# A change to a kernel

A Trainium2 kernel in raw Bass. Each change is traced through the code before it is run; then its result is given, and at the end why.

## The inputs

From the reference program:

~~~python
D_MODEL = 1024
BATCH = 1
SEQ = 256
DEPTH = 2
CHUNK = 64
HEAD_DIM = 64
SWA_HEADS = 8
SWA_KV_HEADS = 2
SWA_WINDOW = 128
WINDOW_CHUNKS = SWA_WINDOW // CHUNK
NUM_BUCKETS = 32
MAX_DISTANCE = 128
GLA_HEADS = 4
GLA_DK = 64
GLA_DV = 128
GLA_GATE_RANK = 16
GLA_GATE_TAU = 16.0
CONV_CH = 512
CONV_K = 3
BRANCH_WIDTH = 512
N_BRANCH = 3
MEM_LEN = 256
X_HEADS = 4
X_HEAD_DIM = D_MODEL // X_HEADS
DENSE_FF = 2816
N_EXPERTS = 8
TOP_K = 2
EXPERT_FF = 3584
MOE_BLOCK = 128
N_DENSE = (DEPTH + 1) // 2
N_MOE = DEPTH // 2
LN_EPS = 1e-5
DEEPNORM_ALPHA = (2 * DEPTH) ** 0.25
DEEPNORM_BETA = (8 * DEPTH) ** -0.25
IN_SPLITS = [SWA_HEADS * HEAD_DIM, SWA_KV_HEADS * HEAD_DIM, SWA_KV_HEADS * HEAD_DIM,
             GLA_HEADS * GLA_DK, GLA_HEADS * GLA_DK, GLA_HEADS * GLA_DV, GLA_HEADS * GLA_DV, GLA_GATE_RANK,
             CONV_CH, CONV_CH, CONV_CH,
             N_BRANCH * D_MODEL]
D_IN = sum(IN_SPLITS)
kernel_name = 'hybrid_gated_swa_gla_conv_moe_deepnorm'
~~~

The reference program's inputs, by name, type and shape:

~~~text
x: float32 [1, 256, 1024]
mem: float32 [1, 256, 1024]
w_in: float32 [2, 1024, 6928]
b_merge: float32 [2, 3, 1024]
attn_sink: float32 [2, 8]
rel_bias: float32 [32, 8]
w_alpha2: float32 [2, 16, 256]
b_alpha2: float32 [2, 256]
gla_gain: float32 [2, 512]
conv_w: float32 [2, 3, 512]
w_branch: float32 [2, 3, 512, 1024]
w_out: float32 [2, 1024, 1024]
ln1_g: float32 [2, 1024]
ln1_b: float32 [2, 1024]
w_xq: float32 [2, 1024, 1024]
w_xkv: float32 [2, 1024, 2048]
w_xo: float32 [2, 1024, 1024]
ln2_g: float32 [2, 1024]
ln2_b: float32 [2, 1024]
w_ff_gu: float32 [1, 1024, 5632]
w_ff_d: float32 [1, 2816, 1024]
w_router: float32 [1, 1024, 8]
b_router: float32 [1, 8]
w_e_gu: float32 [1, 8, 1024, 7168]
w_e_d: float32 [1, 8, 3584, 1024]
ln3_g: float32 [2, 1024]
ln3_b: float32 [2, 1024]
~~~

## The kernel

This version passes the check below. Parts that the changes do not touch are left out, as marked.

~~~python
from contextlib import ExitStack
import concourse.bass as bass
from concourse import mybir
F32 = mybir.dt.float32
F32R = mybir.dt.float32r
I32 = mybir.dt.int32
U32 = mybir.dt.uint32
ALU = mybir.AluOpType
ACT = mybir.ActivationFunctionType
AX = mybir.AxisListType
P = 128
DEPTH = 2
T = 256
TT = T // P
D = 1024
KD = D // P
CHUNK = 64
NC = T // CHUNK
BUCKETS = 32
SWA_HEADS = 8
PAIRS = 4
RANK = 16
BRANCH = 512
KB = BRANCH // P
FF = 2816
EXPERTS = 8
# ... lines 27 to 30 left out
REL = 192
UNIT = 2048
RAW = 6
SPLIT = 3
C_Q, C_K, C_V, C_BQ, C_BK, C_BV, C_BR, C_LR, C_CB, C_CC, C_CH, C_G = (
# ... lines 36 to 42 left out
class Plan:
    def __init__(self):
# ... lines 45 to 47 left out
        self.bank = {}
        self.before = {}
# ... lines 50 to 55 stand in the diff
            if banks is None:
# ... lines 57 to 62 left out
        self.bank[key] = got
    def unit(self, key, floats=UNIT, n=1, ring=0, banks=None):
        self.unit_no[key] = len(self.units)
        self.units.append((key, floats))
# ... lines 67 to 73 stand in the diff
        self.take(key, n, ring, banks)
# ... lines 75 to 83 stand in the diff
        p.unit((l, "bk"))
# ... lines 85 to 111 left out
        for half in range(2):
            for b in range(3):
                p.unit((l, "gate", half, b, 0))
# ... lines 115 to 128 stand in the diff
        p.unit((l, "xq", 2))
# ... lines 130 to 140 left out
        p.step((l, "xo", 3))
# ... lines 142 to 148 stand in the diff
                p.unit((l, "fu", n))
            for n in range(FF // 256):
                last = n == FF // 256 - 1
                p.unit((l, "fd", n), n=0)
                if n == 0:
                    p.take((l, "ffn"), 4, 4)
# ... lines 155 to 161 stand in the diff
    if not first:
# ... lines 163 to 187 left out
def hybrid_layers(nc, t, scratch, out):
    dense = plan_dense()
# ... lines 190 to 195 left out
    U0 = len(dense.units)
    S0 = route.steps
    ctx = ExitStack()
    with ctx:
        KIB = 1024
        base = (nc.sbuf_base + 63) // 64 * 64
        def at(name, shape, dt, off):
            return nc.alloc_sbuf_tensor_at(name, shape, dt, offset=base + int(off))
        def sem(name):
            return ctx.enter_context(nc.semaphore(name))
# ... lines 206 to 209 left out
        xT_hi = at("xT_hi", [P, KD, T], F32R, 104 * KIB)
        xT_lo = at("xT_lo", [P, KD, T], F32R, 112 * KIB)
# ... lines 212 to 217 stand in the diff
        cu = at("cu", [P, KB, T + 8], F32, A0 + 28 * KIB)
        cy = at("cy", [P, KB, T], F32, A0 + 33 * KIB)
        merged_hi = at("merged_hi", [P, KD, T], F32R, A0 + 24 * KIB)
        merged_lo = at("merged_lo", [P, KD, T], F32R, A0 + 32 * KIB)
# ... lines 222 to 224 left out
        gates = at("gates", [P, 2, 4, T], F32, A0 + 40 * KIB)
# ... lines 226 to 233 left out
        gla = at("gla", [P, TT, BRANCH], F32, A0 + 52.5 * KIB)
# ... lines 235 to 241 stand in the diff
        xprob = at("xprob", [P, 4, TT, T], F32, A0 + 48 * KIB)
# ... lines 243 to 248 stand in the diff
        hT_lo = at("hT_lo", [P, NF, T], F32R, A0 + 22 * KIB)
# ... lines 250 to 260 left out
        acc = at("acc", [P, TT, D], F32, 104 * KIB)
# ... lines 262 to 265 left out
        def small(name, shape, dt=F32):
            n = 1
            for s in shape[1:]:
                n *= s
            o = off[0]
            off[0] += (4 * n + 31) // 32 * 32
            return at(name, shape, dt, o)
        mats = small("mats", [P, 3, P])
        ident, later, earlier = (mats[:, i, :] for i in range(3))
        ones = small("ones", [P, P])
        ind = small("ind", [P, 4])
        bias = small("bias", [P, PAIRS, P])
# ... lines 278 to 284 stand in the diff
        w_rt_lo = small("w_rt_lo", [P, KD, EXPERTS], F32R)
# ... lines 286 to 290 left out
# ... lines 291 to 297 stand in the diff
# ... lines 298 to 319 left out
        onehot = at("onehot", [BUCKETS, REL], F32, A0)
        table = at("table", [BUCKETS, SWA_HEADS], F32, A0 + 1 * KIB)
        diag = at("diag", [SWA_HEADS, REL], F32, A0 + 2 * KIB)
        iota = at("iota", [P, P], F32, 118 * KIB)
        iota8 = at("iota8", [P, EXPERTS], F32, 118.5 * KIB)
        bank = [ctx.enter_context(nc.psum_tensor(f"bank{i}", [P, 512], F32)) for i in range(8)]
# ... lines 326 to 329 left out
        step_done = sem("step_done")
        drained = [sem(f"drained{i}") for i in range(8)]
# ... lines 332 to 338 stand in the diff
        gain_loaded = sem("gain_loaded")
        zeroed = sem("zeroed")
        ln_loaded = sem("ln_loaded")
# ... lines 342 to 354 left out
        yb_ready = sem("yb_ready")
        state_ready = sem("state_ready")
        y_ready = sem("y_ready")
        gate_used = sem("gate_used")
        sum_ready = sem("sum_ready")
        var_ready = sem("var_ready")
# ... lines 361 to 366 stand in the diff
# ... lines 367 to 377 left out
        router_ready = sem("router_ready")
        picked_ready = sem("picked_ready")
# ... lines 380 to 385 stand in the diff
                return unit_done, dense.unit_no[key] + 1
            return step_done, dense.step_no[key] + 1
# ... lines 388 to 432 left out
        for i, (key, _) in enumerate(dense.units):
# ... lines 434 to 437 left out
        def _(sp):
# ... lines 439 to 477 left out
            sp.wait_ge(routed, 1)
            over = sp.value_load(ovi[0:1, 0:1], min_val=0, max_val=OVER)
            with sp.If(over > 0):
                with sp.Fori(0, OVER) as m:
# ... lines 482 to 488 stand in the diff
        def _(pool):
            links = [0]
            def link(ins):
                links[0] += 1
                ins.then_inc(pool_link, 1)
# ... lines 494 to 503 stand in the diff
# ... lines 504 to 513 left out
            pool.dma_start(scratch.rearrange("(h i r) -> h i r", h=SWA_HEADS, i=CHUNK),
                           diag[:, :].unsqueeze(1).to_broadcast((SWA_HEADS, CHUNK, REL))).then_inc(bias_out, 16)
            pool.wait_ge(bias_out, 16)
            for g in range(2):
                src = bass.AP(scratch.tensor, scratch.offset + 4 * g * CHUNK * REL + CHUNK - 1,
                              [[REL - 1, CHUNK], [CHUNK * REL, PAIRS], [1, P]])
                load(bias[64 * g:64 * g + 64, :, :], src, bias_loaded)
# ... lines 521 to 560 stand in the diff
                links[0] += 1
                ins.then_inc(act_link, 1)
                act.wait_ge(act_link, links[0])
            def round_until(n):
                for u in range(split[0], min(n, U0)):
                    act.wait_ge(raw_loaded[u % RAW], raw_target[u])
                    if u >= SPLIT:
                        act.wait_ge(unit_done, u - SPLIT + 1)
                    f = dense.units[u][1]
                    act.activation(w_hi[:, u % SPLIT, 0:f], raw[:, u % RAW, 0:f], ACT.Copy).then_inc(hi_ready, 1)
                split[0] = max(split[0], n)
            def ready(key):
                round_until(dense.before[key] + SPLIT)
                act.wait_ge(*product(key))
            def done(ins, key, i=0):
# ... lines 576 to 591 stand in the diff
                    ready((l, "q", n))
                    src = pb((l, "q", n))[:, :].rearrange("p (t c i) -> p t c i", t=2, c=NC)
                    act.activation(q_bd[0:64, 2 * n:2 * n + 2, :, 0:64], src[0:64], ACT.Copy, scale=CHUNK ** -0.5)
# ... lines 595 to 600 stand in the diff
                link(act.activation(kdec[:, 0, :, :], kdec[:, 0, :, :], ACT.Exp, scale=-1.0))
                act.activation(log_a[:, :, :], kdec[:, 0, :, :], ACT.Ln, bias=1.0).then_inc(log1p_ready, 1)
# ... lines 603 to 629 left out
                for half in range(2):
                    for b in range(3):
                        n = (l * 2 + half) * 3 + b
                        if n % 6 >= 2 or l:
                            act.wait_ge(gate_used, n - 1)
                        for i in range(2):
                            key = (l, "gate", half, b, i)
                            ready(key)
                            for j in range(2):
                                tile = b * KD + 4 * half + 2 * i + j
# ... lines 640 to 651 stand in the diff
# ... lines 652 to 675 left out
# ... lines 676 to 683 stand in the diff
                        if n >= 2:
# ... lines 685 to 692 stand in the diff
            def x_hi(r, use0):
                for i in range(2):
                    act.wait_ge(step_done, r)
                    act.activation(xe_hi[:, 4 * i:4 * i + 4, :], bank[i][:, :], ACT.Copy).then_inc(drained[i], 1)
# ... lines 697 to 734 left out
            for i in range(2):
                act.activation(xe_hi[:, 4 * i:4 * i + 4, :], bank[i][:, :], ACT.Copy).then_inc(drained[i], 1)
# ... lines 737 to 740 left out
# ... lines 741 to 747 stand in the diff
            links = [0]
            def link(ins):
                links[0] += 1
                ins.then_inc(dve_link, 1)
                dve.wait_ge(dve_link, links[0])
            def rest_until(n):
                for u in range(split[0], min(n, U0)):
                    dve.wait_ge(hi_ready, u + 1)
                    f = dense.units[u][1]
# ... lines 757 to 764 stand in the diff
            def pb(key, i=0):
                return bank[dense.bank[key][i][0]]
# ... lines 767 to 812 stand in the diff
# ... lines 813 to 950 left out
                done(dve.tensor_tensor(cy[:, 2:4, :], pb(key)[:, :].rearrange("p (c t) -> p c t", c=2), cy[:, 2:4, :],
                                       ALU.mult), key)
# ... lines 953 to 959 stand in the diff
                        key = (l, "branch", half, br_no)
# ... lines 961 to 965 left out
                        if br_no == 0:
# ... lines 967 to 970 left out
                            for i in range(2):
                                b, m = dense.bank[key][i]
# ... lines 973 to 1003 stand in the diff
                    dve.tensor_reduce(xmx[:, h, :], pb(key)[:, :].rearrange("p (t m) -> p t m", t=TT), AX.X, ALU.max,
                                      negate=True).then_inc(xmax_ready, 1)
                def xattn_prob(h):
                    dve.wait_ge(xexp_ready, 4 * l + h + 1)
                    link(dve.reciprocal(xrec[:, h, :], xsum[:, h, :]))
                    dve.sem_inc(drained[dense.bank[(l, "xs", h)][0][0]], 1)
# ... lines 1010 to 1024 left out
                xattn_max(3)
# ... lines 1026 to 1038 stand in the diff
                    b, m = dense.bank[(l, "fg", n)][0]
# ... lines 1040 to 1045 left out
                    src = fprod[:, n % 2, :].rearrange("p (k t) -> p k t", k=2)
# ... lines 1047 to 1062 stand in the diff
            dve.tensor_tensor(lg[:, :, :], bank[4][:, 0:TT * EXPERTS].rearrange("p (t e) -> p t e", t=TT),
                              b_rt[:, :].unsqueeze(1).to_broadcast((P, TT, EXPERTS)), ALU.add).then_inc(drained[4], 1)
# ... lines 1065 to 1175 left out
            with dve.If(over > 0):
                with dve.Fori(0, OVER) as m:
# ... lines 1178 to 1185 stand in the diff
                pe.matmul(dst, l_hi, r_hi, start=first, stop=False)
# ... lines 1187 to 1192 left out
            def begin(key):
# ... lines 1194 to 1196 left out
                hi, lo = weights(key)
# ... lines 1198 to 1219 stand in the diff
            def begin_step(key):
                await_banks(pe, dense.bank[key])
            def after(key, i=0):
                b, n = dense.bank[key][i]
                pe.wait_ge(drained[b], n + 1)
            def transposes(key, src, k0):
                begin_step(key)
                for k in range(2):
                    for i in range(TT):
# ... lines 1229 to 1249 stand in the diff
                    toks = slice(CHUNK * w, CHUNK * w + P)
                    for k in range(KD):
# ... lines 1252 to 1257 stand in the diff
                token_form((l, "bk"), xT_hi, xT_lo)
# ... lines 1259 to 1267 left out
                for c in range(NC):
# ... lines 1269 to 1273 left out
                    last.then_inc(step_done, 1)
# ... lines 1275 to 1280 stand in the diff
                    last = pe.matmul(dst, lrT[0:RANK + 1, P * i:P * i + P], alpha2[0:RANK + 1, l, :], start=True, stop=True)
                last.then_inc(step_done, 1)
# ... lines 1283 to 1345 left out
                for half in range(2):
                    for b in range(3):
# ... lines 1348 to 1351 left out
                        if half == 0 and b == 1:
# ... lines 1353 to 1374 stand in the diff
# ... lines 1375 to 1418 left out
                for h in range(4):
# ... lines 1420 to 1434 stand in the diff
                for n in range(FF // 256):
                    pe.wait_ge(h_ready, n + 1)
                    hi, lo = (w.rearrange("p (k n) -> p k n", k=2) for w in begin((l, "fd", n)))
                    for k in range(2):
                        kk = 2 * n + k
                        for i in range(TT):
                            toks = slice(P * i, P * i + P)
                            for h in range(2):
                                cols = slice(512 * h, 512 * h + 512)
# ... lines 1444 to 1452 stand in the diff
# ... lines 1453 to 1563 left out
    mats = np.stack([np.eye(P), (same & (n[:, None] > n[None, :])) / 16.0, n[:, None] < n[None, :]])
    ind = np.zeros((P, 4))
# ... lines 1566 to 1569 left out
    half, exact = BUCKETS // 2, BUCKETS // 4
# ... lines 1571 to 1573 left out
    onehot = np.zeros((BUCKETS, REL))
    onehot[bucket, np.arange(len(rel))] = 1.0
# ... lines 1576 to 1580 left out
def kernel(**inputs):
# ... lines 1582 to 1585 left out
# ... lines 1586 to 1591 stand in the diff
# ... lines 1592 to 1596 left out
~~~

## The check

Each version is built for the chip and then run in the instruction-level simulator with its race detector on. The run must end, and the outputs must be finite and agree with the reference within bounds. A version can fail by a data race, a semaphore race, a deadlock, NaN or inf, wrong values, a read of memory that it has not written, or a refusal by the build. The simulator fills memory that was never written with NaN and refuses most reads of bytes that still belong to an earlier tile.

## Change 1, to the kernel above

~~~diff
--- before.py
+++ after.py
@@ -50,6 +50,7 @@
         self.used = [0] * 8
         self.steps = 0
         self.ring = {0: 0, 4: 0}
+        self.rounded = {}
     def take(self, key, n, ring, banks=None):
         got = []
         for i in range(n):
@@ -67,7 +68,9 @@
         self.before[key] = len(self.units)
         if n:
             self.take(key, n, ring, banks)
-    def step(self, key, n=1, ring=4, banks=None):
+    def step(self, key, n=1, ring=4, banks=None, rounded=False):
+        if rounded:
+            self.rounded[key] = len(self.rounded) + 1
         self.step_no[key] = self.steps
         self.steps += 1
         self.before[key] = len(self.units)
@@ -75,9 +78,11 @@
 def plan_dense():
     p = Plan()
     for i in range(4):
-        p.step(("xT", 0, 0, i))
+        p.step(("xT", 0, 0, i), rounded=True)
     for l in range(DEPTH):
         p.unit((l, "kv"), n=2)
+        if l == 0:
+            p.step("bias")
         p.unit((l, "q", 0))
         p.unit((l, "q", 1))
         p.unit((l, "lr"), floats=KD * RANK)
@@ -115,14 +120,15 @@
                 p.unit((l, "gate", half, b, 1))
                 p.unit((l, "branch", half, b), n=2)
         for n in range(4):
+            p.step((l, "memT", n), rounded=True)
+        for n in range(4):
             p.unit((l, "out", n))
-            p.step((l, "memT", n))
         for n in range(4):
             p.unit((l, "xk", n))
+        for i in range(4):
+            p.step(("xT", l, 1, i), rounded=True)
         for n in range(4):
             p.unit((l, "xv", n))
-        for i in range(4):
-            p.step(("xT", l, 1, i))
         p.unit((l, "xq", 0))
         p.unit((l, "xq", 1))
         p.step((l, "xs", 0))
@@ -142,7 +148,7 @@
         for n in range(4):
             p.unit((l, "xw", n))
         for i in range(4):
-            p.step(("xT", l, 2, i))
+            p.step(("xT", l, 2, i), rounded=True)
         if l == 0:
             for n in range(FF // 256):
                 p.unit((l, "fg", n))
@@ -155,7 +161,7 @@
             p.unit_no[(l, "ffn")] = p.unit_no[(l, "fd", FF // 256 - 1)]
             p.before[(l, "ffn")] = len(p.units)
             for i in range(4):
-                p.step(("xT", 1, 0, i))
+                p.step(("xT", 1, 0, i), rounded=True)
     return p
 def plan_expert(first):
     p = Plan()
@@ -212,6 +218,7 @@
         A0 = 120 * KIB
         y_hi = at("y_hi", [P, 3, KB, T], F32R, A0)
         y_lo = at("y_lo", [P, 3, KB, T], F32R, A0 + 12 * KIB)
+        gain = at("gain", [P, BRANCH], F32, A0 + 20 * KIB)
         q_bd = at("q_bd", [P, PAIRS, NC, P], F32, A0 + 24 * KIB)
         prob = at("prob", [P, NC, PAIRS, P], F32, A0 + 32 * KIB)
         cc = at("cc", [P, KB, T], F32, A0 + 24 * KIB)
@@ -235,7 +242,7 @@
         msum = at("msum", [P, 4, T], F32, A0 + 64.5 * KIB)
         memT_hi = at("memT_hi", [P, KD, T], F32R, A0)
         memT_lo = at("memT_lo", [P, KD, T], F32R, A0 + 8 * KIB)
-        mem_tok = at("mem_tok", [P, TT, D], F32, A0 + 16 * KIB)
+        mem_tok = at("mem_tok", [P, TT, D], F32, A0 + 48 * KIB)
         xkT = at("xkT", [P, KD, T], F32, A0 + 24 * KIB)
         xv = at("xv", [P, TT, D], F32, A0 + 32 * KIB)
         xqT = at("xqT", [P, KD, T], F32, A0 + 40 * KIB)
@@ -243,6 +250,7 @@
         xprobT = at("xprobT", [P, 4, TT, T], F32, A0 + 64 * KIB)
         xoT_hi = at("xoT_hi", [P, KD, T], F32R, A0)
         xoT_lo = at("xoT_lo", [P, KD, T], F32R, A0 + 8 * KIB)
+        xn = at("xn", [P, 4, 2, T], F32, A0 + 48 * KIB)
         ln_gb = at("ln_gb", [P, 2, D], F32, A0 + 56 * KIB)
         NF = FF // P
         hT_hi = at("hT_hi", [P, NF, T], F32R, A0)
@@ -278,7 +286,6 @@
         sink = small("sink", [P, DEPTH, PAIRS])
         w_conv = small("w_conv", [P, DEPTH, 3, KB])
         b_gate = small("b_gate", [P, DEPTH, 3 * KD])
-        gain = small("gain", [P, BRANCH])
         alpha2 = small("alpha2", [P, DEPTH, T])
         w_rt = small("w_rt", [P, KD, EXPERTS])
         w_rt_hi = small("w_rt_hi", [P, KD, EXPERTS], F32R)
@@ -291,7 +298,8 @@
         sk = small("sk", [P, NC, PAIRS])
         dec = small("dec", [P, 2, NC])
         ms = small("ms", [P, TT, 4])
-        stats = small("stats", [P, TT, 2, 6])
+        ln_f = small("ln_f", [P, 2, 3 * DEPTH, KD])
+        stats = small("stats", [P, TT, 4, 6])
         mv = small("mv", [P, TT, 2])
         rstd = small("rstd", [P, TT])
         nmr = small("nmr", [P, TT])
@@ -332,7 +340,7 @@
         x_loaded = sem("x_loaded")
         const_loaded = sem("const_loaded")
         bias_in = sem("bias_in")
-        bias_mm = sem("bias_mm")
+        mats_loaded = sem("mats_loaded")
         bias_diag = sem("bias_diag")
         bias_out = sem("bias_out")
         bias_loaded = sem("bias_loaded")
@@ -361,6 +369,9 @@
         sqrt_ready = sem("sqrt_ready")
         scale_ready = sem("scale_ready")
         act_normed = sem("act_normed")
+        dve_normed = sem("dve_normed")
+        rounded = sem("rounded")
+        merged_ready = sem("merged_ready")
         ln_dve = sem("ln_dve")
         ln_pool = sem("ln_pool")
         xmax_ready = sem("xmax_ready")
@@ -380,6 +391,7 @@
         routed = sem("routed")
         xtok_ready = sem("xtok_ready")
         out_sent = sem("out_sent")
+        CONSTS = 16 * 12
         block = ctx.enter_context(nc.Block())
         def product(key):
             if key in dense.unit_no:
@@ -482,7 +494,7 @@
                     e = sp.value_load(ovi[0:1, bass.ds(m + 1, 1)], min_val=0, max_val=EXPERTS - 1)
                     expert(m + EXPERTS, e)
             for i in range(TT):
-                sp.wait_ge(ln_dve if i == 0 else ln_pool, 3 * DEPTH)
+                sp.wait_ge(*((ln_dve, 1) if i == 0 else (ln_pool, 3 * DEPTH)))
                 sp.dma_start(out[0, i * P:(i + 1) * P, :], x[:, i, :]).then_inc(out_sent, 16)
             sp.wait_ge(out_sent, 16 * TT)
         @block.gpsimd
@@ -494,10 +506,10 @@
                 pool.wait_ge(pool_link, links[0])
             def load(dst, src, s=const_loaded):
                 pool.dma_start(dst, src).then_inc(s, 16)
-            load(mats[:, :, :], t["c_mats"].rearrange("i p n -> p i n"))
-            load(ind[:, :], t["c_ind"])
             load(table[:, :], t["rel_bias"], bias_in)
             load(onehot[:, :], t["c_onehot"], bias_in)
+            load(ind[:, :], t["c_ind"])
+            load(ln_f[:, :, :, :].rearrange("p a n k -> p (a n k)"), t["ln_f"].rearrange("p a n k -> p (a n k)"))
             load(alpha2[0:RANK, :, :], t["w_alpha2"].rearrange("l r n -> r l n"))
             load(alpha2[RANK:RANK + 1, :, :], t["b_alpha2"].rearrange("(o l) n -> o l n", o=1))
             load(w_conv[:, :, :, :].rearrange("p l k c -> p (l k c)"),
@@ -521,40 +533,47 @@
             def zero_offdiagonal(l):
                 if l:
                     pool.wait_ge(*product(("xT", 1, 0, 0)))
-                else:
-                    pool.wait_ge(bias_mm, 1)
                 link(pool.memset(q_bd[0:64, :, :, 64:P].rearrange("p a b n -> p (a b) n"), 0.0))
                 link(pool.memset(q_bd[64:P, :, :, 0:64].rearrange("p a b n -> p (a b) n"), 0.0))
                 link(pool.memset(state[0:64, :, :, P:T].rearrange("p a b n -> p (a b) n"), 0.0))
                 pool.memset(state[64:P, :, :, 0:P].rearrange("p a b n -> p (a b) n"), 0.0).then_inc(zeroed, 1)
                 pool.wait_ge(zeroed, l + 2)
-            def layer_norm(n, g, b, l, free):
-                pool.wait_ge(*free)
-                pool.dma_start(ln_gb[:, 0, :], g[l:l + 1, :].to_broadcast((P, D))).then_inc(ln_loaded, 16)
-                pool.dma_start(ln_gb[:, 1, :], b[l:l + 1, :].to_broadcast((P, D))).then_inc(ln_loaded, 16)
+            def load_gains(n):
+                l, w = divmod(n, 3)
+                for i, v in enumerate((f"ln{w + 1}_g", f"ln{w + 1}_b")):
+                    pool.dma_start(ln_gb[:, i, :], t[v][l:l + 1, :].to_broadcast((P, D))).then_inc(ln_loaded, 16)
+            def gain_and_bias(i):
+                link(pool.tensor_tensor(x[:, i, :], x[:, i, :], ln_gb[:, 0, :], ALU.mult))
+                return pool.tensor_tensor(x[:, i, :], x[:, i, :], ln_gb[:, 1, :], ALU.add)
+            def layer_norm(n, transposed):
+                load_gains(n)
                 pool.wait_ge(ln_loaded, 32 * (n + 1))
-                pool.wait_ge(act_normed, n + 1)
-                link(pool.tensor_tensor(x[:, 1, :], x[:, 1, :], ln_gb[:, 0, :], ALU.mult))
-                pool.tensor_tensor(x[:, 1, :], x[:, 1, :], ln_gb[:, 1, :], ALU.add).then_inc(ln_pool, 1)
+                pool.wait_ge(*product(transposed + (3,)))
+                link(gain_and_bias(0))
+                gain_and_bias(1).then_inc(ln_pool, 1)
                 pool.wait_ge(ln_pool, n + 1)
             for l in range(DEPTH):
+                zero_offdiagonal(l)
+                load(gain[:, :], t["gla_gain"][l:l + 1, :].to_broadcast((P, BRANCH)), gain_loaded)
                 if l:
-                    pool.wait_ge(yb_ready, 1)
-                load(gain[:, :], t["gla_gain"][l:l + 1, :].to_broadcast((P, BRANCH)), gain_loaded)
-                zero_offdiagonal(l)
-                pool.wait_ge(*product((l, "branch", 1, 2)))
+                    layer_norm(2, ("xT", 1, 0))
+                pool.wait_ge(*product((l, "ybT", 1)))
                 pool.dma_start(mem_tok[:, :, :], t["mem"].rearrange("o (t p) d -> p (o t) d", p=P))\
                     .then_inc(mem_loaded, 16)
-                layer_norm(3 * l, t["ln1_g"], t["ln1_b"], l, product((l, "branch", 1, 2)))
-                layer_norm(3 * l + 1, t["ln2_g"], t["ln2_b"], l, (ln_dve, 3 * l + 1))
-                if l == 0:
-                    layer_norm(2, t["ln3_g"], t["ln3_b"], l, (ln_dve, 2))
+                pool.wait_ge(*product((l, "branch", 1, 2)))
+                layer_norm(3 * l, ("xT", l, 1))
+                layer_norm(3 * l + 1, ("xT", l, 2))
             pool.wait_ge(step_done, route.step_no["logits"] + 1)
             load(iota[:, :], t["c_iota"][0:1, :].to_broadcast((P, P)), late_loaded)
             load(iota8[:, :], t["c_iota"][0:1, 0:EXPERTS].to_broadcast((P, EXPERTS)), late_loaded)
-            layer_norm(5, t["ln3_g"], t["ln3_b"], 1, (ln_dve, 5))
+            load_gains(3 * DEPTH - 1)
+            pool.wait_ge(ln_loaded, 32 * 3 * DEPTH)
+            pool.wait_ge(act_normed, 6 * DEPTH)
+            gain_and_bias(1).then_inc(ln_pool, 1)
+            pool.wait_ge(ln_pool, 3 * DEPTH)
         @block.scalar
         def _(act):
+            act.dma_start(mats[:, :, :], t["c_mats"].rearrange("i p n -> p i n")).then_inc(mats_loaded, 16)
             split = [0]
             links = [0]
             def link(ins):
@@ -576,16 +595,35 @@
                 ins.then_inc(drained[dense.bank[key][i][0]], 1)
             def pb(key, i=0):
                 return bank[dense.bank[key][i][0]]
-            def normalize(n):
+            def normalize(n, src=x):
                 act.wait_ge(var_ready, n + 1)
                 act.activation(rstd[:, :], nmr[:, :], ACT.Sqrt).then_inc(sqrt_ready, 1)
                 act.wait_ge(scale_ready, n + 1)
-                act.activation(x[:, 1, :], x[:, 1, :], ACT.Identity, scale=rstd[:, 1:2], bias=nmr[:, 1:2])\
-                   .then_inc(act_normed, 1)
+                for h in range(2):
+                    cols = slice(512 * h, 512 * h + 512)
+                    act.activation(x[:, 1, cols], src[:, 1, cols], ACT.Identity, scale=rstd[:, 1:2], bias=nmr[:, 1:2])\
+                       .then_inc(act_normed, 1)
+            def round_product(key, dst, ahead=SPLIT):
+                round_until(dense.before[key] + ahead)
+                act.wait_ge(*product(key))
+                i = key[-1]
+                act.activation(dst[:, 2 * i:2 * i + 2, :], pb(key)[:, :].rearrange("p (k t) -> p k t", k=2), ACT.Copy)\
+                   .then_inc(rounded, 1)
+            def normalized_features(l, w, n, ahead=SPLIT):
+                for i in range(4):
+                    key = ("xT", l, w, i)
+                    round_until(dense.before[key] + ahead)
+                    act.wait_ge(*product(key))
+                    for k in range(2):
+                        kk = 2 * i + k
+                        ins = act.activation(xn[:, i, k, :], pb(key)[:, T * k:T * k + T], ACT.Identity,
+                                             scale=ln_f[:, 0, n, kk:kk + 1], bias=ln_f[:, 1, n, kk:kk + 1])
+                    ins.then_inc(rounded, 1)
+            for i in range(4):
+                round_product(("xT", 0, 0, i), xT_hi, ahead=2)
+            act.wait_ge(const_loaded, CONSTS)
             for l in range(DEPTH):
                 ready((l, "kv"))
-                if l == 0:
-                    act.wait_ge(bias_mm, 1)
                 done(act.activation(vwin[:, :, :], pb((l, "kv"), 1)[:, 0:3 * P], ACT.Copy), (l, "kv"), 1)
                 act.wait_ge(zeroed, l + 2)
                 for n in range(2):
@@ -595,6 +633,8 @@
                     done(act.activation(q_bd[64:P, 2 * n:2 * n + 2, :, 64:P], src[64:P], ACT.Copy,
                                         scale=CHUNK ** -0.5), (l, "q", n))
                 ready((l, "bv", 0))
+                if l:
+                    act.wait_ge(ln_pool, 3)
                 done(act.activation(bv[:, :, 0:256], pb((l, "bv", 0))[:, :], ACT.Copy), (l, "bv", 0))
                 ready((l, "z"))
                 link(act.activation(kdec[:, 0, :, :], pb((l, "z"))[:, :], ACT.Abs))
@@ -640,12 +680,14 @@
                                 ins = act.activation(gates[:, n % 2, 2 * i + j, :], pb(key)[:, T * j:T * j + T],
                                                      ACT.Sigmoid, bias=b_gate[:, l, tile:tile + 1])
                             done(ins, key)
-                round_until(dense.before[(l, "memT", 3)] + SPLIT)
+                for n in range(4):
+                    round_product((l, "memT", n), memT_hi)
+                round_until(dense.before[(l, "out", 3)] + SPLIT)
+                normalize(3 * l)
                 for n in range(4):
                     ready((l, "xk", n))
                     done(act.activation(xkT[:, 2 * n:2 * n + 2, :], pb((l, "xk", n))[:, :], ACT.Copy), (l, "xk", n))
-                    if n == 1:
-                        normalize(3 * l)
+                normalized_features(l, 1, 3 * l)
                 for n in range(4):
                     ready((l, "xv", n))
                     done(act.activation(xv[:, :, 256 * n:256 * n + 256], pb((l, "xv", n))[:, :], ACT.Copy), (l, "xv", n))
@@ -676,8 +718,9 @@
                 xattn_scores(3)
                 xattn_probT(2)
                 xattn_probT(3)
-                round_until(dense.before[(l, "xw", 3)] + SPLIT)
+                round_until(dense.before[(l, "xw", 3)] + 2)
                 normalize(3 * l + 1)
+                normalized_features(l, 2, 3 * l + 1, ahead=2)
                 if l == 0:
                     for n in range(FF // 256):
                         ready((l, "fg", n))
@@ -685,8 +728,10 @@
                             act.wait_ge(h_ready, n - 1)
                         done(act.activation(fsilu[:, n % 2, :], pb((l, "fg", n))[:, :], ACT.Silu)
                              , (l, "fg", n))
-                    round_until(dense.before[(l, "ffn")] + SPLIT)
+                    round_until(dense.before[(l, "ffn")] + 2)
                     normalize(2)
+                    normalized_features(1, 0, 2, ahead=2)
+            round_until(U0)
             act.wait_ge(top_ready, 1)
             act.activation(wts[:, :, 1], wts[:, :, 1], ACT.Exp).then_inc(exp_top, 1)
             HF = FF // 256
@@ -741,7 +786,7 @@
             with act.If(over > 0):
                 with act.Fori(0, OVER) as m:
                     expert(m + EXPERTS)
-            normalize(5)
+            normalize(5, acc)
         @block.vector
         def _(dve):
             split = [0]
@@ -757,8 +802,8 @@
                     dve.tensor_tensor(w_lo[:, u % SPLIT, 0:f], raw[:, u % RAW, 0:f],
                                       w_hi[:, u % SPLIT, 0:f].bitcast(F32), ALU.subtract).then_inc(lo_ready, 1)
                 split[0] = max(split[0], n)
-            def ready(key):
-                rest_until(dense.before[key] + SPLIT)
+            def ready(key, ahead=SPLIT):
+                rest_until(dense.before[key] + ahead)
                 dve.wait_ge(*product(key))
             def done(ins, key, i=0):
                 ins.then_inc(drained[dense.bank[key][i][0]], 1)
@@ -767,46 +812,59 @@
             def split_to(hi, lo, src):
                 link(dve.tensor_copy(hi, src))
                 return dve.tensor_tensor(lo, src, hi.bitcast(F32), ALU.subtract)
-            def feature_split(l, w):
+            def rest_of(key, hi, lo, ahead=SPLIT):
+                ready(key, ahead)
+                dve.wait_ge(rounded, dense.rounded[key])
+                i = key[-1]
+                done(dve.tensor_tensor(lo[:, 2 * i:2 * i + 2, :], pb(key)[:, :].rearrange("p (k t) -> p k t", k=2),
+                                       hi[:, 2 * i:2 * i + 2, :].bitcast(F32), ALU.subtract), key)
+            def split_features(l, w, ahead=SPLIT):
                 for i in range(4):
                     key = ("xT", l, w, i)
-                    ready(key)
-                    src = pb(key)[:, :].rearrange("p (k t) -> p k t", k=2)
-                    done(split_to(xT_hi[:, 2 * i:2 * i + 2, :], xT_lo[:, 2 * i:2 * i + 2, :], src), key)
-            def layer_norm(n, src):
+                    ready(key, ahead)
+                    dve.wait_ge(rounded, dense.rounded[key])
+                    done(split_to(xT_hi[:, 2 * i:2 * i + 2, :], xT_lo[:, 2 * i:2 * i + 2, :], xn[:, i, :, :]), key)
+            def layer_norm(n, parts, src=x):
                 for i in range(TT):
-                    for h in range(2):
-                        link(dve.bn_stats(stats[:, i, h, :], src[:, i, 512 * h:512 * h + 512]))
-                for i in range(TT):
-                    link(dve.bn_aggr(mv[:, i, :], stats[:, i, :, :].rearrange("p a b -> p (a b)")))
+                    ins = dve.bn_aggr(mv[:, i, :], stats[:, i, 0:parts, :].rearrange("p a b -> p (a b)"))
+                link(ins)
                 dve.tensor_scalar(nmr[:, :], mv[:, :, 1], LN_EPS, None, ALU.add).then_inc(var_ready, 1)
                 dve.wait_ge(sqrt_ready, n + 1)
                 link(dve.reciprocal(rstd[:, :], rstd[:, :]))
                 dve.scalar_tensor_tensor(out=nmr[:, :], in0=mv[:, :, 0], scalar=-1.0, in1=rstd[:, :],
                                          op0=ALU.mult, op1=ALU.mult).then_inc(scale_ready, 1)
-                link(dve.tensor_scalar(x[:, 0, :], src[:, 0, :], mv[:, 0, 0:1], rstd[:, 0:1], ALU.subtract, ALU.mult))
-                dve.wait_ge(ln_loaded, 32 * (n + 1))
-                link(dve.tensor_tensor(x[:, 0, :], x[:, 0, :], ln_gb[:, 0, :], ALU.mult))
-                dve.tensor_tensor(x[:, 0, :], x[:, 0, :], ln_gb[:, 1, :], ALU.add).then_inc(ln_dve, 1)
-            def add_residual(key, n):
-                ready(key)
+                for h in range(2):
+                    cols = slice(512 * h, 512 * h + 512)
+                    dve.tensor_scalar(x[:, 0, cols], src[:, 0, cols], mv[:, 0, 0:1], rstd[:, 0:1], ALU.subtract, ALU.mult)\
+                       .then_inc(dve_normed, 1)
+            def add_residual(key, n, ahead=SPLIT):
+                ready(key, ahead)
                 dst = x[:, :, 256 * n:256 * n + 256]
                 done(dve.scalar_tensor_tensor(out=dst, in0=dst, scalar=ALPHA,
                                               in1=pb(key)[:, :].rearrange("p (t n) -> p t n", t=TT),
                                               op0=ALU.mult, op1=ALU.add), key)
+                b, m = dense.bank[key][0]
+                dve.wait_ge(drained[b], m + 1)
+                for i in range(TT):
+                    ins = dve.bn_stats(stats[:, i, n, :], x[:, i, 256 * n:256 * n + 256])
+                link(ins)
             link(dve.memset(lrT[0:32, :], 1.0))
-            dve.wait_ge(bias_mm, 1)
-            dve.tensor_copy(diag[:, :], bank[7][0:SWA_HEADS, 0:REL]).then_inc(bias_diag, 1)
-            feature_split(0, 0)
-            dve.wait_ge(const_loaded, 16 * 12)
-            dve.wait_ge(zeroed, 1)
-            link(dve.tensor_copy(w_rt_hi[:, :, :], w_rt[:, :, :]))
-            dve.tensor_tensor(w_rt_lo[:, :, :], w_rt[:, :, :], w_rt_hi[:, :, :].bitcast(F32), ALU.subtract)\
-               .then_inc(router_ready, 1)
+            for i in range(4):
+                rest_of(("xT", 0, 0, i), xT_hi, xT_lo, ahead=2)
             for l in range(DEPTH):
                 key = (l, "kv")
                 ready(key)
                 done(dve.tensor_copy(kT[:, :], pb(key)[:, 0:T]), key)
+                if l == 0:
+                    ready("bias")
+                    done(dve.tensor_copy(diag[:, :], pb("bias")[0:SWA_HEADS, 0:REL]), "bias")
+                    b, m = dense.bank["bias"][0]
+                    dve.wait_ge(drained[b], m + 1)
+                    dve.sem_inc(bias_diag, 1)
+                    dve.wait_ge(const_loaded, CONSTS)
+                    link(dve.tensor_copy(w_rt_hi[:, :, :], w_rt[:, :, :]))
+                    dve.tensor_tensor(w_rt_lo[:, :, :], w_rt[:, :, :], w_rt_hi[:, :, :].bitcast(F32), ALU.subtract)\
+                       .then_inc(router_ready, 1)
                 key = (l, "lr")
                 ready(key)
                 done(dve.tensor_copy(lr[:, :, :], pb(key)[:, 0:TT * RANK].rearrange("p (t r) -> p t r", t=TT)), key)
@@ -953,7 +1011,7 @@
                 b, n = dense.bank[key][0]
                 dve.wait_ge(drained[b], n + 1)
                 split_to(y_hi[:, 2, :, :], y_lo[:, 2, :, :], cy[:, :, :]).then_inc(y_ready, 1)
-                dve.wait_ge(y_ready, 3 * l + 1)
+                dve.wait_ge(y_ready, l + 1)
                 for half in range(2):
                     for br_no in range(3):
                         n = (l * 2 + half) * 3 + br_no
@@ -973,31 +1031,28 @@
                                 dve.wait_ge(drained[b], m + 1)
                             dve.sem_inc(gate_used, 1)
                             continue
-                        g = gates[:, n % 2, :, :]
                         for i in range(2):
-                            gi = gates[:, n % 2, 2 * i:2 * i + 2, :]
-                            done(dve.tensor_tensor(gi, pb(key, i)[:, :].rearrange("p (c t) -> p c t", c=2), gi, ALU.mult),
+                            g = gates[:, n % 2, 2 * i:2 * i + 2, :]
+                            m_i = msum[:, 2 * i:2 * i + 2, :]
+                            done(dve.tensor_tensor(g, pb(key, i)[:, :].rearrange("p (c t) -> p c t", c=2), g, ALU.mult),
                                  key, i)
-                        for i in range(2):
                             b, m = dense.bank[key][i]
                             dve.wait_ge(drained[b], m + 1)
-                        dve.tensor_tensor(msum[:, :, :], msum[:, :, :], g, ALU.add).then_inc(gate_used, 1)
-                        dve.wait_ge(gate_used, n + 1)
-                    split_to(merged_hi[:, 4 * half:4 * half + 4, :], merged_lo[:, 4 * half:4 * half + 4, :], msum[:, :, :])\
-                        .then_inc(y_ready, 1)
-                    dve.wait_ge(y_ready, 3 * l + 2 + half)
+                            link(dve.tensor_tensor(m_i, m_i, g, ALU.add))
+                            if br_no == 2:
+                                k = 4 * half + 2 * i
+                                split_to(merged_hi[:, k:k + 2, :], merged_lo[:, k:k + 2, :], m_i).then_inc(merged_ready, 1)
+                                dve.wait_ge(merged_ready, 4 * l + 2 * half + i + 1)
+                        dve.sem_inc(gate_used, 1)
+                for n in range(4):
+                    rest_of((l, "memT", n), memT_hi, memT_lo)
+                if l:
+                    dve.wait_ge(ln_pool, 3)
                 for n in range(4):
                     add_residual((l, "out", n), n)
-                    key = (l, "memT", n)
-                    ready(key)
-                    done(split_to(memT_hi[:, 2 * n:2 * n + 2, :], memT_lo[:, 2 * n:2 * n + 2, :],
-                                  pb(key)[:, :].rearrange("p (k t) -> p k t", k=2)), key)
-                rest_until(dense.before[(l, "xk", 1)] + SPLIT)
-                b, n = dense.bank[(l, "out", 3)][0]
-                dve.wait_ge(drained[b], n + 1)
-                layer_norm(3 * l, x)
+                layer_norm(3 * l, 4)
+                split_features(l, 1)
                 rest_until(dense.before[(l, "xv", 3)] + SPLIT)
-                feature_split(l, 1)
                 def xattn_max(h):
                     key = (l, "xs", h)
                     ready(key)
@@ -1026,13 +1081,11 @@
                 xattn_prob(3)
                 for h in range(1, 4):
                     xattn_out(h)
+                dve.wait_ge(ln_pool, 3 * l + 1)
                 for n in range(4):
-                    add_residual((l, "xw", n), n)
-                b, n = dense.bank[(l, "xw", 3)][0]
-                dve.wait_ge(drained[b], n + 1)
-                rest_until(dense.before[("xT", l, 2, 3)] + SPLIT)
-                layer_norm(3 * l + 1, x)
-                feature_split(l, 2)
+                    add_residual((l, "xw", n), n, ahead=2 if n == 3 else SPLIT)
+                layer_norm(3 * l + 1, 4)
+                split_features(l, 2, ahead=2)
                 if l:
                     continue
                 for n in range(FF // 256):
@@ -1047,16 +1100,20 @@
                     split_to(hT_hi[:, 2 * n:2 * n + 2, :], hT_lo[:, 2 * n:2 * n + 2, :], src).then_inc(h_ready, 1)
                     dve.wait_ge(h_ready, n + 1)
                 key = (l, "ffn")
-                ready(key)
+                ready(key, 2)
+                dve.wait_ge(ln_pool, 2)
                 for i in range(TT):
                     for h in range(2):
                         dst = x[:, i, 512 * h:512 * h + 512]
                         done(dve.scalar_tensor_tensor(out=dst, in0=dst, scalar=ALPHA, in1=pb(key, 2 * i + h)[:, :],
                                                       op0=ALU.mult, op1=ALU.add), key, 2 * i + h)
-                for b, n in dense.bank[key]:
-                    dve.wait_ge(drained[b], n + 1)
-                layer_norm(2, x)
-                feature_split(1, 0)
+                        b, n = dense.bank[key][2 * i + h]
+                        dve.wait_ge(drained[b], n + 1)
+                        ins = dve.bn_stats(stats[:, i, h, :], dst)
+                link(ins)
+                layer_norm(2, 2)
+                split_features(1, 0, ahead=2)
+            rest_until(U0)
             dve.wait_ge(ln_pool, 3 * DEPTH - 1)
             split_to(xtok_hi[:, :, :], xtok_lo[:, :, :], x[:, :, :]).then_inc(xtok_ready, 1)
             dve.wait_ge(step_done, route.step_no["logits"] + 1)
@@ -1178,8 +1235,15 @@
                     expert(m + EXPERTS)
             dve.drain().then_inc(sum_ready, 1)
             dve.wait_ge(sum_ready, 1)
-            link(dve.tensor_copy(x[:, :, :], acc[:, :, :]))
-            layer_norm(5, x)
+            for i in range(TT):
+                for h in range(2):
+                    ins = dve.bn_stats(stats[:, i, h, :], acc[:, i, 512 * h:512 * h + 512])
+            link(ins)
+            layer_norm(5, 2, acc)
+            dve.wait_ge(dve_normed, 6 * DEPTH)
+            dve.wait_ge(ln_loaded, 32 * 3 * DEPTH)
+            link(dve.tensor_tensor(x[:, 0, :], x[:, 0, :], ln_gb[:, 0, :], ALU.mult))
+            dve.tensor_tensor(x[:, 0, :], x[:, 0, :], ln_gb[:, 1, :], ALU.add).then_inc(ln_dve, 1)
         @block.tensor
         def _(pe):
             def product3(dst, l_hi, l_lo, r_hi, r_lo, first, last):
@@ -1198,22 +1262,26 @@
                 return hi, lo
             def pb(key, i=0):
                 return bank[dense.bank[key][i][0]]
-            def feature_form(key, a_hi, a_lo, kt=KD, tiles=2):
+            def feature_form(key, a_hi, a_lo, kt=KD, tiles=2, by_tile=None):
                 hi, lo = begin(key)
                 hi, lo = (w.rearrange("p (k n) -> p k n", k=kt) for w in (hi, lo))
                 for n in range(tiles):
                     dst = pb(key, n // 2)[:, T * (n % 2):T * (n % 2) + T]
                     for k in range(kt):
+                        if by_tile and n == 0 and k % 2 == 0:
+                            by_tile(k // 2)
                         wh, wl = hi[:, k, P * n:P * n + P], lo[:, k, P * n:P * n + P]
                         last = product3(dst, wh, wl, a_hi[:, k, :], a_lo[:, k, :], k == 0, k == kt - 1)
                 last.then_inc(unit_done, 1)
-            def token_form(key, a_hi, a_lo):
+            def token_form(key, a_hi, a_lo, by_tile=None):
                 hi, lo = (w.rearrange("p (k n) -> p k n", k=KD) for w in begin(key))
                 cols = hi.shape[2]
                 for i in range(TT):
                     dst = pb(key)[:, cols * i:cols * i + cols]
                     for k in range(KD):
                         toks = slice(P * i, P * i + P)
+                        if by_tile and i == 0 and k % 2 == 0:
+                            by_tile(k // 2)
                         last = product3(dst, a_hi[:, k, toks], a_lo[:, k, toks], hi[:, k, :], lo[:, k, :],
                                         k == 0, k == KD - 1)
                 last.then_inc(unit_done, 1)
@@ -1229,21 +1297,21 @@
                         last = pe.transpose(pb(key)[:, T * k + P * i:T * k + P * i + P],
                                             src[:, i, P * (k0 + k):P * (k0 + k) + P], ident)
                 last.then_inc(step_done, 1)
-            def x_to_features(l, w):
+            def x_to_features(l, w, n=None):
                 for i in range(4):
+                    if n is not None and i % 2 == 0:
+                        pe.wait_ge(dve_normed, 2 * n + i // 2 + 1)
+                        pe.wait_ge(act_normed, 2 * n + i // 2 + 1)
                     transposes(("xT", l, w, i), x, 2 * i)
-            pe.wait_ge(bias_in, 32)
-            pe.matmul(bank[7][0:SWA_HEADS, 0:REL], table[:, :], onehot[:, :], start=True, stop=True).then_inc(bias_mm, 1)
-            pe.wait_ge(bias_diag, 1)
             pe.wait_ge(x_loaded, 16)
-            pe.wait_ge(const_loaded, 16 * 12)
+            pe.wait_ge(mats_loaded, 16)
             x_to_features(0, 0)
             for l in range(DEPTH):
-                for i in range(4):
-                    after(("xT", l, 0, i))
                 key = (l, "kv")
                 hi, lo = (w.rearrange("p (k n) -> p k n", k=KD) for w in begin(key))
                 for k in range(KD):
+                    if k % 2 == 0:
+                        after(("xT", l, 0, k // 2))
                     product3(pb(key)[:, 0:T], hi[:, k, 0:P], lo[:, k, 0:P], xT_hi[:, k, :], xT_lo[:, k, :],
                              k == 0, k == KD - 1)
                 for w in range(3):
@@ -1252,6 +1320,11 @@
                         last = product3(pb(key, 1)[:, P * w:P * w + P], xT_hi[:, k, toks], xT_lo[:, k, toks],
                                         hi[:, k, P:2 * P], lo[:, k, P:2 * P], k == 0, k == KD - 1)
                 last.then_inc(unit_done, 1)
+                if l == 0:
+                    begin_step("bias")
+                    pe.wait_ge(bias_in, 32)
+                    pe.matmul(pb("bias")[0:SWA_HEADS, 0:REL], table[:, :], onehot[:, :], start=True, stop=True)\
+                      .then_inc(step_done, 1)
                 feature_form((l, "q", 0), xT_hi, xT_lo)
                 feature_form((l, "q", 1), xT_hi, xT_lo)
                 token_form((l, "lr"), xT_hi, xT_lo)
@@ -1275,6 +1348,7 @@
                 token_form((l, "bv", 0), xT_hi, xT_lo)
                 key = (l, "z")
                 begin_step(key)
+                pe.wait_ge(const_loaded, CONSTS)
                 after((l, "lrT"))
                 for i in range(TT):
                     dst = pb(key)[:, T * i:T * i + T]
@@ -1353,22 +1427,19 @@
                             after((l, "ybT", 0))
                             after((l, "ybT", 1))
                         if half == 0 and b == 2:
-                            pe.wait_ge(y_ready, 3 * l + 1)
+                            pe.wait_ge(y_ready, l + 1)
                         feature_form((l, "branch", half, b), y_hi[:, b], y_lo[:, b], kt=KB, tiles=4)
-                pe.wait_ge(y_ready, 3 * l + 3)
                 pe.wait_ge(mem_loaded, 16 * (l + 1))
                 for n in range(4):
-                    token_form((l, "out", n), merged_hi, merged_lo)
                     transposes((l, "memT", n), mem_tok, 2 * n)
                 for n in range(4):
-                    after((l, "memT", n))
+                    token_form((l, "out", n), merged_hi, merged_lo,
+                               (lambda k: pe.wait_ge(merged_ready, 4 * l + k + 1)) if n == 0 else None)
                 for n in range(4):
-                    feature_form((l, "xk", n), memT_hi, memT_lo)
+                    feature_form((l, "xk", n), memT_hi, memT_lo, by_tile=(lambda k: after((l, "memT", k))) if n == 0 else None)
+                x_to_features(l, 1, 3 * l)
                 for n in range(4):
                     token_form((l, "xv", n), memT_hi, memT_lo)
-                pe.wait_ge(ln_dve, 3 * l + 1)
-                pe.wait_ge(ln_pool, 3 * l + 1)
-                x_to_features(l, 1)
                 for i in range(4):
                     after(("xT", l, 1, i))
                 def xattn_scores(h):
@@ -1420,15 +1491,13 @@
                     after((l, "xo", h))
                 for n in range(4):
                     token_form((l, "xw", n), xoT_hi, xoT_lo)
-                pe.wait_ge(ln_dve, 3 * l + 2)
-                pe.wait_ge(ln_pool, 3 * l + 2)
-                x_to_features(l, 2)
-                for i in range(4):
-                    after(("xT", l, 2, i))
+                x_to_features(l, 2, 3 * l + 1)
                 if l:
+                    for i in range(4):
+                        after(("xT", l, 2, i))
                     continue
                 for n in range(FF // 256):
-                    feature_form((l, "fg", n), xT_hi, xT_lo)
+                    feature_form((l, "fg", n), xT_hi, xT_lo, by_tile=(lambda k: after(("xT", l, 2, k))) if n == 0 else None)
                     feature_form((l, "fu", n), xT_hi, xT_lo)
                 key = (l, "ffn")
                 await_banks(pe, dense.bank[key])
@@ -1444,9 +1513,7 @@
                                 last = product3(pb(key, 2 * i + h)[:, :], hT_hi[:, kk, toks], hT_lo[:, kk, toks],
                                                 hi[:, k, cols], lo[:, k, cols], kk == 0, kk == NF - 1)
                     last.then_inc(unit_done, 1)
-                pe.wait_ge(ln_dve, 3)
-                pe.wait_ge(ln_pool, 3)
-                x_to_features(1, 0)
+                x_to_features(1, 0, 2)
             b, n = route.bank["logits"][0]
             pe.wait_ge(drained[b], n)
             pe.wait_ge(router_ready, 1)
@@ -1586,6 +1653,8 @@
     arrays = {name: np.ascontiguousarray(inputs[name]) for name in _INS}
     arrays["conv_w"] = np.ascontiguousarray(arrays["conv_w"].reshape(DEPTH, 3, KB, P).transpose(3, 0, 1, 2))
     arrays["b_merge"] = np.ascontiguousarray(arrays["b_merge"].reshape(DEPTH, 3 * KD, P).transpose(2, 0, 1))
+    arrays["ln_f"] = np.ascontiguousarray(np.stack([
+        np.stack([arrays[f"ln{w}_{v}"] for w in (1, 2, 3)], 1).reshape(3 * DEPTH, KD, P) for v in "gb"]).transpose(3, 0, 1, 2))
     arrays.update(shape_constants())
     t = {name: nc.dram_tensor(name, a.shape, mybir.dt.from_np(a.dtype), kind="ExternalInput").ap()
          for name, a in arrays.items()}
~~~

### Trace

1. The hunks, in order.
- Plan: `rounded` dict; `step(..., rounded=)`; new step "bias" after the layer 0 kv unit; memT steps moved before the out units; ("xT", l, 1) moved before xv.
- Layout: `gain` at A0+20K (2 KiB), `mem_tok` at A0+48K, `xn` at A0+48K (8 KiB); `ln_f` added to the small area; `stats` widened to 4 parts.
- Semaphores: `bias_mm` removed; `mats_loaded`, `dve_normed`, `rounded`, `merged_ready` added; `CONSTS` = 192.
- SP: the output wait becomes `ln_dve` 1 / `ln_pool` 6.
- Pool: mats load removed, ln_f load added; Pool now applies gain and bias to both halves of x after the transposes; the gain load is moved.
- ACT: mats DMA, halved `normalize`, `round_product`, `normalized_features`, a `ln_pool` wait before bv.
- DVE: `rest_of`, `split_features`, statistics inside `add_residual`, half-tile merging, final norm from `acc`.
- PE: bias matmul after kv, `by_tile` waits, new order of memT, xT and xv.
- Host: the `ln_f` array.

2. Constant counts. One const load (mats) leaves and one (ln_f) enters, so 12 × 16 = 192 still holds. Does ACT's early `act.wait_ge(const_loaded, CONSTS)` close a cycle? DVE's `ready((0,"kv"))` rests units 0..3 and needs ACT's rounding of units 2 and 3, which sits behind that wait. Pool's `bias_diag` wait must therefore follow all const loads. From line 514 on, every line up to `zero_offdiagonal` is printed and none is a const load. The place of the `bias_diag` wait within 504-513 is not shown. It serves the scratch DMA on line 514, so no cycle is visible.

3. Startup weights. `ahead=2` rounds units 0 and 1 without `unit_done`. PE transposes x after `x_loaded` and `mats_loaded`, then kv uses unit 0. ACT's `ready(kv)` rounds unit 3 after `unit_done` 1, which kv supplies. DVE then reaches `ready("bias")` with before = 1, limit 4, already done. PE's bias step needs a ring-4 bank whose xT use DVE has drained. DVE drains bias, waits and increments `bias_diag`; Pool proceeds to `zeroed` 2, for which ACT waits after draining kv. No cycle.

4. Did ACT's removed `bias_mm` wait protect vwin from lying over onehot or table (A0 to A0+2K)? Previously PE issued kv only after `bias_diag`, so that wait was implied; now kv precedes the bias matmul. The offsets of kT and vwin are in omitted lines, so this cannot be closed in bytes. The printed A0..A0+24K map holds y_hi and y_lo, live in the same phase. Pool's removed wait is implied if `bias_diag` is waited for before the scratch DMA.

5. Bank and `drained` order. Plan order against PE order: kv, bias, q; memT 0-3, out 0-3, xk 0-3, xT(l,1), xv 0-3. They agree. Bias is drained once by DVE. For xT and memT only DVE increments `drained`, after `dve.wait_ge(rounded, ...)`, so ACT's read is over and the two engines do not meet in a bank. `rounded[key]` is 1..4 for xT(0,0), 5..8 for memT 0, 9..12, 13..16, then 17..20 for xT(1,0); ACT issues them in that order. The bias step shifts the ring by one; dense code takes banks through `pb`. The literal `bank[4]` for logits belongs to `route`, whose construction is left out.

6. Merge loop. DVE increments `merged_ready` at half 0: 1, 2; half 1: 3, 4; layer 1: 5..8. PE's out 0 waits `4*l + k + 1` for k = 0..3 at feature tiles 0, 2, 4, 6, which match `k = 4*half + 2*i`. `y_ready` now rises once a layer, with waits at l+1. All `gates` reads are waited for, by `drained` or `link`, before `sem_inc(gate_used)`.

7. Weight ring around memT. Let U be the unit count after branch(1,2). ACT rounds through U+2, needing `unit_done` U; PE reaches that first. `round_until(before[out 3]+3)` goes through xk 2, needing out 3 done. DVE has supplied lo for out 0..2 in the merge loop and out 3 in `ready(out 0)`. ACT then enters `normalize` while DVE finishes residuals and sends `var_ready`. PE can run xk 0..2. xk 3 is rounded by ACT in `ready(xk 0)` and rested by DVE in `split_features`, whose limit is xv 2; that loop emits lo for xk 3 before needing hi for xv 2. No cycle.

8. Weight ring elsewhere. For xw 3, ahead=2 rounds two units past it, needing only xw 2 done. For ffn, two units past fd; kv is then ready. At the end `round_until(U0)` and `rest_until(U0)` find the counts complete.

9. Normalisation counts. Each norm gives two `act_normed` and two `dve_normed`. PE waits 2n+1 before tiles 0-3 and 2n+2 before tiles 4-7: columns 0-511 and 512-1023. Six norms give 12, as the final waits ask. Reuse of nmr and rstd by the next norm is behind PE's transposes, which wait for both engines. The Trainium skill warns of stale same-engine statistics on VectorE: bn_stats → aggr passes a `link`, aggr → nmr another, and the reciprocal is linked. ACT and VectorE queues are strict FIFO by the skill, so a link on the last of a pair is the one waited for.

10. x in place. Pool writes x after `product(transposed + (3,))`, thus after both normalisations and all transposes. The next touches wait: xw on `ln_pool` 3l+1, ffn on 2, layer 1 out on 3, xtok on 5. ln_pool gets 1, 2 in layer 0, 3, 4, 5 in layer 1, then 6, meeting SP's wait. `ln_loaded` runs 32 to 192 in the same order. Final: Pool has x[:,1] and DVE x[:,0], both reading `ln_gb`.

11. Values. Host: stack over w gives [DEPTH,3,D], reshaped to (6,KD,P), index 3l+w, then transposed to [P,2,6,KD]. The calls pass n = 3l, 3l+1 and 2 for ln1, ln2, ln3. Scale and bias are [P,1] SBUF operands, legal on ScalarE. Four equal bn_stats parts of 256 aggregate like two of 512.

12. Aliases.
- `gain` 20..22K lies in y_lo[:,2] (20..24K), written by the conv split on DVE, the last work before the gates; the GLA gain read is in omitted DVE lines but belongs before it. In layer 1 its load follows xT(1,0,0), after every fd read of hT_hi (0..22K).
- `mem_tok` 48..56K crosses gla (52.5..56.5K); its load waits ybT 1, PE's last gla-phase read.
- `xn` follows the memT transposes; xprob follows after(xT,l,1). In w = 2, PE transposes come after the xprob transposes; in ffn, fg waits after(xT,l,2) tile by tile.
- memT_hi over y_hi: memT products follow branch(1,2).

13. `ln_gb` 56..64K in layer 1 is now live while layer 1 starts. ACT writes bv only after `ln_pool` 3. Whether state, bk or another GLA buffer written before that lies in 56..64K is in omitted layout lines; gla itself descends from bv. The wait put exactly before bv fits a layout where bv is the first such writer. This stays open but shows no fault.

14. Removed `dve.wait_ge(zeroed, 1)`: later DVE work depends on q_bd products, which need ACT's `zeroed` ≥ 2. DVE's earlier writes kT, lr and router halves have no printed Pool writer. Space: the small area loses 2048 B and gains 384 + 96 B.

15. Weighing. Counts, plan order, banks and numerical indices all agree, and no certain fault is found. The riskiest new access is the late `ln_gb` load and use under layer 1's first products, closed as far as printed by `act.wait_ge(ln_pool, 3)`; should a hidden buffer lie there, a data race would come first. The forecast is that the version passes.

Verdict before the run: it passes the check (chance of passing: 77 in 100).

### Result

The version passed the check.

## Why change 1 passed

A near version failed with a data race:

~~~text
PsumBankConflict: PSUM bank conflict (core 0): DVE READ(bank5) and the earlier Activation READ(bank5) both use PSUM bank 5, partitions 0-31, and nothing orders them: the earlier instruction is Activation instruction #113 and engine DVE is only synchronized with Activation instructions through #110.
Prior Instruction I-1557 : ACT Activation out=[dt.float32r@xT_hi_53_set+256:[[2048, 128], [1, 256]]] in=[dt.float32@bank5_set+256:[[512, 128], [1, 256]], dt.float32@ln_f_127_set+49:[[96, 128], [1, 1]], dt.float32@ln_f_127_set+1:[[96, 128], [1, 1]], 0] func=ActivationFunctionType.Identity  update:S[rounded]++1
[cut]
~~~

From that version to this one (the hunks that bear on the fault; 7 others are left out):

~~~diff
--- before.py
+++ after.py
@@ -251,5 +251,5 @@
         xoT_hi = at("xoT_hi", [P, KD, T], F32R, A0)
         xoT_lo = at("xoT_lo", [P, KD, T], F32R, A0 + 8 * KIB)
-        xn = at("xn", [P, 2, T], F32, A0 + 54 * KIB)
+        xn = at("xn", [P, 4, 2, T], F32, A0 + 48 * KIB)
         ln_gb = at("ln_gb", [P, 2, D], F32, A0 + 56 * KIB)
         NF = FF // P
@@ -604,16 +604,20 @@
                     act.activation(x[:, 1, cols], src[:, 1, cols], ACT.Identity, scale=rstd[:, 1:2], bias=nmr[:, 1:2])\
                        .then_inc(act_normed, 1)
-            def round_product(key, dst, n=None, ahead=SPLIT):
+            def round_product(key, dst, ahead=SPLIT):
                 round_until(dense.before[key] + ahead)
                 act.wait_ge(*product(key))
-                src = pb(key)[:, :].rearrange("p (k t) -> p k t", k=2)
                 i = key[-1]
-                if n is None:
-                    act.activation(dst[:, 2 * i:2 * i + 2, :], src, ACT.Copy).then_inc(rounded, 1)
-                    return
-                for k in range(2 * i, 2 * i + 2):
-                    ins = act.activation(dst[:, k, :], src[:, k - 2 * i, :], ACT.Identity, scale=ln_f[:, 0, n, k:k + 1],
-                                         bias=ln_f[:, 1, n, k:k + 1])
-                ins.then_inc(rounded, 1)
+                act.activation(dst[:, 2 * i:2 * i + 2, :], pb(key)[:, :].rearrange("p (k t) -> p k t", k=2), ACT.Copy)\
+                   .then_inc(rounded, 1)
+            def normalized_features(l, w, n, ahead=SPLIT):
+                for i in range(4):
+                    key = ("xT", l, w, i)
+                    round_until(dense.before[key] + ahead)
+                    act.wait_ge(*product(key))
+                    for k in range(2):
+                        kk = 2 * i + k
+                        ins = act.activation(xn[:, i, k, :], pb(key)[:, T * k:T * k + T], ACT.Identity,
+                                             scale=ln_f[:, 0, n, kk:kk + 1], bias=ln_f[:, 1, n, kk:kk + 1])
+                    ins.then_inc(rounded, 1)
             for i in range(4):
                 round_product(("xT", 0, 0, i), xT_hi, ahead=2)
@@ -816,19 +819,10 @@
                 done(dve.tensor_tensor(lo[:, 2 * i:2 * i + 2, :], pb(key)[:, :].rearrange("p (k t) -> p k t", k=2),
                                        hi[:, 2 * i:2 * i + 2, :].bitcast(F32), ALU.subtract), key)
-            def normalized_rests(l, w, n, ahead=SPLIT):
+            def split_features(l, w, ahead=SPLIT):
                 for i in range(4):
                     key = ("xT", l, w, i)
                     ready(key, ahead)
-                    src = pb(key)[:, :].rearrange("p (k t) -> p k t", k=2)
-                    for k in range(2):
-                        kk = 2 * i + k
-                        ins = dve.tensor_scalar(xn[:, k, :], src[:, k, :], ln_f[:, 0, n, kk:kk + 1],
-                                                ln_f[:, 1, n, kk:kk + 1], ALU.mult, ALU.add)
-                    link(ins)
                     dve.wait_ge(rounded, dense.rounded[key])
-                    done(dve.tensor_tensor(xT_lo[:, 2 * i:2 * i + 2, :], xn[:, :, :],
-                                           xT_hi[:, 2 * i:2 * i + 2, :].bitcast(F32), ALU.subtract), key)
-                    b, m = dense.bank[key][0]
-                    dve.wait_ge(drained[b], m + 1)
+                    done(split_to(xT_hi[:, 2 * i:2 * i + 2, :], xT_lo[:, 2 * i:2 * i + 2, :], xn[:, i, :, :]), key)
             def layer_norm(n, parts, src=x):
                 for i in range(TT):
~~~

The risky point is a PSUM bank with two readers. For each `("xT", l, w, i)` step after a norm, ACT reads the product's bank to apply `ln_f`.

In the near version DVE read the same bank. Its `dve.tensor_scalar(xn[:, k, :], src[:, k, :], ...)` stood before `dve.wait_ge(rounded, dense.rounded[key])`, so nothing ordered it after ACT's `Identity` reads. The message shows this: a DVE READ of bank5 against Activation instruction #113, with DVE synchronized only through #110. The ACT operand offsets, `ln_f` 1 and 49, are n = 0, k = 1, so the prior instruction belongs to tile 0 of the first norm. The DVE instruction is not printed in the cut message; that it is this `tensor_scalar` is likely.

In this version ACT writes `xn[:, i, k, :]` and raises `rounded`. DVE waits for it, then splits from `xn` in SBUF without touching the bank. The increment of `drained` follows that wait, so PE cannot refill the bank under ACT either. The four-tile `xn` gives each tile its own bytes.

In `rest_of`, DVE still reads PSUM, but after the `rounded` wait.

The deciding rule is in the message and the Trainium skill's PSUM page: two engines must be ordered on one bank and quadrant, reads against reads included.

On a chip. No chip run of this version is shown, and a pass in the simulator leaves that open.

The trace in hindsight. The forecast was right. Step 5 reached the deciding point, that "the two engines do not meet in a bank", but its reason is too weak: in the near version too `drained` rose only after `dve.wait_ge(rounded, ...)`. What decides is that no DVE read of the bank stands before that wait. Recounting the `rounded` values, the ring limits of steps 7 and 8, and the byte sums of steps 12 and 14 gives the same numbers. Step 15 ranked the `ln_gb` load as riskiest, whereas the near failure lay at step 5's place.

Steps 2, 4, 12 and 13 rested in part on left-out lines: the place of the `bias_diag` wait, the offsets of `kT` and `vwin`, the DVE read of `gain`, and the GLA buffers in 56..64K. The pass settles these doubts for the simulator only.

To carry over. When a change makes two engines consume one PSUM product, check that the second engine's first read of the bank, not only its last, stands after the wait on the first engine, even where both only read.
